# A change to a kernel

A Trainium2 kernel in Tile. Each change is traced through the code before it is run; then its result is given, and at the end why.

## The inputs

From the reference program:

~~~python
D_MODEL = 2048
BATCH = 1
SEQ = 256
DEPTH = 1
N_META = 16
BLOCK_Q = 128
D_MIX = D_MODEL
D_ATTN = D_MIX // 2
D_CONV = D_MIX - D_ATTN
ATTN_HEAD_DIM = 128
N_ATTN_HEADS = D_ATTN // ATTN_HEAD_DIM
CONV_GROUP_DIM = 128
N_CONV_GROUPS = D_CONV // CONV_GROUP_DIM
GROUP_DIM = 128
N_GROUPS = D_MIX // GROUP_DIM
CONV_WIDTH = 3
D_FF = -(-8 * D_MODEL // (3 * 256)) * 256
D_IN = 3 * D_ATTN + 3 * D_CONV + N_ATTN_HEADS
EPS = 1e-6
NEG = -1e30
HEAD_DIM = 128
ATTN_WIDTH = D_MODEL // 2
ATTN_HEADS = ATTN_WIDTH // HEAD_DIM
POOL_WIDTH = D_MODEL // 2
POOL_WINDOWS = (2, 4, 8, 16)
POOL_GROUPS = len(POOL_WINDOWS)
POOL_GROUP_WIDTH = POOL_WIDTH // POOL_GROUPS
DILATED_PATTERNS = ((128, 1), (512, 4), (2048, 16))
SUB_BLOCK = 128
D_FF_2 = 4 * D_MODEL
ROPE_THETA = 10000.0
LN_EPS = 1e-5
DEEPNORM_ALPHA = (2.0 * DEPTH) ** 0.25
DEEPNORM_BETA = (8.0 * DEPTH) ** -0.25
IN_WIDTH = 3 * ATTN_WIDTH + POOL_WIDTH + 2 * D_MODEL
_drawn_inputs = setup_inputs
def setup_inputs(seed=0):
    out = dict(first_inputs(seed))
    for name, value in second_inputs(seed + 1).items():
        if name != "x":
            out[name + "_2"] = value
    return out
def setup_inputs(seed=0):
    import zlib
    import numpy as np
    out = dict(_drawn_inputs(seed))
    spreads = {}
    factors = {'out_gain': 3.715,
     'norm_ffn': 5.068,
     'final_norm': 2.877,
     'pool_scale_2': 4.137,
     'ln_mix_b_2': 2.691,
     'ln_ff_b_2': 2.769}
    for name, (base, spread) in spreads.items():
        noise = np.random.default_rng([zlib.crc32(name.encode()), seed]).standard_normal(out[name].shape)
        drawn = base * np.exp(spread * noise) if base else spread * noise
        out[name] = __import__('jax').numpy.asarray(drawn.astype(out[name].dtype))
    for name, factor in factors.items():
        out[name] = (out[name] * factor).astype(out[name].dtype)
    return out
~~~

## The kernel

This version passes the check below. Parts that the changes do not touch are left out, as marked.

~~~python
import numpy as np
from contextlib import ExitStack
import concourse.bass as bass
import concourse.tile as tile
from concourse import mybir
from concourse._compat import with_exitstack
F32 = mybir.dt.float32
F32R = mybir.dt.float32r
I32 = mybir.dt.int32
AF = mybir.ActivationFunctionType
OP = mybir.AluOpType
AX = mybir.AxisListType
PSUM = bass.MemoryType.PSUM
P = 128
D = 2048
KD = D // P
SEQ = 256
META = 16
T1 = SEQ + META
H = 8
DFF = 5632
DFF2 = 8192
EPS = 1e-6
LN_EPS = 1e-5
NEG = -1e30
SCALE = 128.0 ** -0.5
ALPHA = 2.0 ** 0.25
WINDOWS = (2, 4, 8, 16)
TWO_PI = 2.0 * np.pi
C_NMIX, C_CONV, C_GAIN, C_NFFN, C_NFIN, C_PSC, C_LNG, C_LNB, C_BF, N_PAR = (
# ... lines 31 to 33 left out
def _split_2pi():
    parts, rest = [], TWO_PI
    for _ in range(2):
        e = np.floor(np.log2(rest))
        unit = 2.0 ** (e - 11)
# ... lines 39 to 44 left out
def block_kernel(ctx: ExitStack, tc: tile.TileContext, xT, params, cst, invc, msk, positions,
# ... lines 46 to 48 left out
    UK = 2
    wraw = ctx.enter_context(tc.tile_pool(name="wraw", bufs=4))
    whi = ctx.enter_context(tc.tile_pool(name="whi", bufs=4))
    wlo = ctx.enter_context(tc.tile_pool(name="wlo", bufs=4))
    cp = ctx.enter_context(tc.tile_pool(name="cp", bufs=1))
    act = ctx.enter_context(tc.tile_pool(name="act", bufs=14))
# ... lines 55 to 62 stand in the diff
        return f"{s}_{uid[0]}"
    def big(shape, dt=F32, s="big"):
        return act.tile(shape, dt, tag="act", name=nm(s))
    def small(n=SEQ, s="sm", dt=F32, p=P):
        return sm.tile([p, n], dt, tag="sm", name=nm(s))
    def evac(n=SEQ, s="ev"):
        return ev.tile([P, n], F32, tag="ev", name=nm(s))
    def bank(s="pm"):
        return psm.tile([P, 512], F32, tag="pm", name=nm(s))
# ... lines 72 to 77 stand in the diff
            return S.preload_act_table_set(name)
# ... lines 79 to 113 stand in the diff
        t = evac(s="fb")
        S.copy(t, ps[:, SEQ:])
        V.tensor_add(t, ps[:, :SEQ], t)
        return t
    def split_to(dst, src, n=None):
        S.copy(dst[:, 0], src)
        V.tensor_sub(dst[:, 1], src, dst[:, 0].bitcast(F32))
    def split_scaled(dst, src, g):
        S.activation(dst[:, 0], src, AF.Copy, scale=g)
        V.scalar_tensor_tensor(dst[:, 1], src, g, dst[:, 0].bitcast(F32), op0=OP.mult, op1=OP.subtract)
    def newton_rsqrt(dst, v, n, p=P):
# ... lines 125 to 127 left out
        last = S.activation(r, r, AF.Exp, scale=-0.5)
# ... lines 129 to 131 left out
        V.scalar_tensor_tensor(dst, a, 1.5, r, op0=OP.add, op1=OP.mult)
        return last
    def rsqrt(dst, src, mul, eps, n, p=P):
        v = small(n, "rv", p=p)
        V.tensor_scalar(v, src, mul, eps, op0=OP.mult, op1=OP.add)
        return newton_rsqrt(dst, v, n, p)
    par = cp.tile([P, N_PAR], F32, name="par")
    cs = cp.tile([P, N_CST], F32, name="cs")
    mk = cp.tile([P, N_2], F32, name="mk")
# ... lines 141 to 199 stand in the diff
    V.tensor_copy(ang, pi)
    V.tensor_scalar_mul(ang, ang, cs[:, K_FRQ:K_FRQ + 1])
    MAGIC = 1.5 * 2.0 ** 23
    kk_ = small(s="kk")
    V.tensor_scalar(kk_, ang, float(np.float32(1.0 / TWO_PI)), MAGIC, op0=OP.mult, op1=OP.add)
    V.tensor_scalar_add(kk_, kk_, -MAGIC)
    kh = small(s="kh")
    V.tensor_scalar(kh, kk_, 1.0 / 2048, MAGIC, op0=OP.mult, op1=OP.add)
# ... lines 208 to 210 left out
        for part in (kh, kk_):
# ... lines 212 to 215 left out
    S.activation(cos, ang, AF.Abs)
    V.tensor_scalar(cos, cos, -1.0, float(np.float32(np.pi / 2)), op0=OP.mult, op1=OP.add)
    with tc.issue_after(loaded.ins):
        S.activation(sin, ang, AF.Sin)
        last = S.activation(cos, cos, AF.Sin)
    loaded = tables("natural_log_exp_and_others", last)
    V.tensor_scalar_mul(sin, sin, cs[:, K_SGN:K_SGN + 1])
    for g in range(2):
# ... lines 224 to 293 stand in the diff
        rsqrt(r, pg[:, :SEQ], 1.0 / P, EPS, SEQ)
        V.scalar_tensor_tensor(o, o, par[:, C_GAIN + gi:C_GAIN + gi + 1], r, op0=OP.mult, op1=OP.mult)
        split_to(ys[gi // 4][:, gi % 4], o)
    def heads1():
        for h in range(H):
            ps_ = []
            for i in range(2):
                n = META + (i + 1) * P
                s = side()
                mm(s[:, :n], q1[:, h, i * P:(i + 1) * P], k1[:, h, :n], start=True, stop=False)
                for a in range(2):
                    mm(s[:, :n], sel[:, h], cr[a][:, :n], start=False, stop=(a == 1))
                p = small(T1, "p")[:, :n]
                m0 = M_1 + i * 144
                V.scalar_tensor_tensor(p, s[:, :n], cq[:, i, h:h + 1], mk[:, m0:m0 + n],
                                       op0=OP.add, op1=OP.add)
                mx = tiny.tile([P, 1], F32, tag="t1", name=nm("mx"))
                V.tensor_reduce(mx, p, axis=AX.X, op=OP.max, negate=True)
                l = tiny.tile([P, 1], F32, tag="t1", name=nm("l"))
                S.activation(p, p, AF.Exp, bias=mx, accum_out=l)
                V.reciprocal(l, l)
# ... lines 315 to 321 stand in the diff
                for j in range(i + 1):
                    nc.tensor.transpose(pt[:, j * P:(j + 1) * P], p[:, META + j * P:META + (j + 1) * P], ident)
                nc.tensor.transpose(pt[:META, 2 * P:3 * P], p[:, :META], ident)
                t = small(SEQ, "pT")
# ... lines 326 to 336 stand in the diff
            S.activation(sq, po[:, :SEQ], AF.Square)
# ... lines 338 to 353 stand in the diff
        for f in range(4):
            w = [par[:, C_CONV + j * 8 + g * 4 + f:C_CONV + j * 8 + g * 4 + f + 1] for j in range(3)]
            S.activation(cv[:, f], u[:, f, 0:SEQ], AF.Copy, scale=w[0])
# ... lines 357 to 370 stand in the diff
        else:
            t = evac(s="sq")
            S.activation(t, v, AF.Square)
            V.tensor_add(acc, acc, t)
    def ones_sum(acc):
        p = side()
        mm(p[:, :SEQ], ones, acc, start=True, stop=True)
        return p[:, :SEQ]
    hres = [big([P, 8, SEQ], s="hres") for _ in range(2)]
    hs = []
    nc.gpsimd.dma_start(mk, msk[:, M_2:M_2 + N_2])
    for g in range(4):
        xr = big([P, 4, SEQ], s="xres")
# ... lines 384 to 390 stand in the diff
            hv = hres[j // 8][:, j % 8]
            V.tensor_add(hv, ps[:, :SEQ], t)
# ... lines 393 to 399 stand in the diff
        for g in range(g0, g1):
            gt = big([P, 4, SEQ], s="gt")
            for f, ps in enumerate(ws_group(w_gate, g * 512, hs, KD)):
                t = fold(ps)
                V.tensor_mul(t, t, rs2)
                silu = S.activation(gt[:, f], t, AF.Silu)
            hc = big([P, 4, 2, SEQ], F32R, s="hid")
            hid.append(hc)
            for f, ps in enumerate(ws_group(w_up, g * 512, hs, KD)):
                t = fold(ps)
                V.tensor_mul(t, t, rs2)
                V.tensor_mul(t, t, gt[:, f])
                split_to(hc[:, f], t)
        wd = w_down[g0 * 512:g1 * 512]
        for g in range(4):
            if part == 1:
# ... lines 416 to 422 stand in the diff
                V.tensor_add(t, ps[:, SEQ:], hv)
                V.tensor_add(hv, ps[:, :SEQ], t)
                if part == 1:
                    split_scaled(xc[:, f], hv, par[:, C_NFIN + j:C_NFIN + j + 1])
# ... lines 427 to 481 stand in the diff
        sw = small(s="sw")
        S.copy(sw[0:64], t[64:128])
        S.copy(sw[64:128], t[0:64])
        V.tensor_mul(dst, t, rope[:, a, 0])
        V.tensor_mul(sw, sw, rope[:, a, 1])
        V.tensor_add(dst, dst, sw)
    heads_last = [None]
    def heads2(g, q, k, v):
        for f in range(4):
            ps_ = []
            for i in range(2):
                n = (i + 1) * P
                m0 = i * P
                s = side()
                mm(s[:, :n], q[:, f, i * P:(i + 1) * P], k[:, f, :n], start=True, stop=True)
                s2 = small(s="s2")
                V.tensor_add(s2[:, :n], s[:, :n], mk[:, m0:m0 + n])
                mx = tiny.tile([P, 1], F32, tag="t1", name=nm("mx"))
                V.tensor_reduce(mx, s2[:, :n], axis=AX.X, op=OP.max, negate=True)
                p = small(s="p2")
                with tc.issue_after(loaded.ins):
                    heads_last[0] = S.activation(p[:, :n], s2[:, :n], AF.Exp, bias=mx)
                l = tiny.tile([P, 1], F32, tag="t1", name=nm("l"))
                V.scalar_tensor_tensor(p[:, :n], p[:, :n], 1.0, mk[:, M_CNT - M_2 + m0:M_CNT - M_2 + m0 + n],
                                       op0=OP.mult, op1=OP.mult, accum_out=l)
                V.reciprocal(l, l)
# ... lines 508 to 513 stand in the diff
            nc.tensor.transpose(pt[:, 2 * P:3 * P], ps_[1][:, P:2 * P], ident)
            t0 = small(s="pT0")
            S.copy(t0, pt[:, :2 * P])
            t1 = small(P, "pT1")
            V.tensor_copy(t1, pt[:, 2 * P:3 * P])
            yield
            po = side()
            mm(po[:, :SEQ], v[:, 0, f], t0, start=True, stop=False)
            mm(po[:, P:SEQ], v[:, 1, f], t1, start=False, stop=True)
            d = oa[g][:, f]
# ... lines 524 to 544 stand in the diff
            wh, wl = load_unit(w_in2, k0, UK, 2048 + g * 512)
            for kk in range(UK):
# ... lines 547 to 559 stand in the diff
            V.scalar_tensor_tensor(hv, hv, par[:, C_NFIN + j:C_NFIN + j + 1], rs3a,
# ... lines 561 to 577 stand in the diff
    loaded = tables("natural_log_exp_and_others", last)
    ms = []
    for g in range(4):
        mc = big([P, 4, 2, SEQ], F32R, s="ms")
        ms.append(mc)
        ma = big([P, 4, SEQ], s="ma")
        ga = gates[g // 2][:, g % 2]
        gp = gates[2 + g // 2][:, g % 2]
        for f, ps in enumerate(ws_group(w_ba, g * 512, oa, 8)):
            t = fold(ps)
            V.tensor_mul(ma[:, f], t, ga[:, f])
        for f, ps in enumerate(ws_group(w_bp, g * 512, yp, 8)):
# ... lines 590 to 592 left out
            split_to(mc[:, f], t)
    acc_m = acc
    acc_1, acc_2, m0, d = (rope[:, a // 2, a % 2] for a in range(4))
    def sums(j, hv):
        if j == 0:
            S.copy(acc_1, hv)
            S.activation(acc_2, hv, AF.Square)
            V.tensor_scalar_add(acc_2, acc_2, LN_EPS * D / P)
# ... lines 601 to 613 stand in the diff
        for j in list(range(8, KD)) + list(range(8)):
            hv = hres[j // 8][:, j % 8]
            V.tensor_sub(hv, hv, m0)
            if j < 8:
                sums(j, hv)
            if j % 4 == 3 or j in (1, 5):
                yield
    p_1 = p_2 = None
# ... lines 622 to 628 stand in the diff
            V.tensor_add(t, ps[:, SEQ:], hv)
            V.tensor_add(hv, ps[:, :SEQ], t)
            if j == 0:
                V.tensor_copy(acc_m, hv)
# ... lines 633 to 644 stand in the diff
    var = small(s="var")
    V.scalar_tensor_tensor(var, p_2[:, :SEQ], 1.0 / D, d2, op0=OP.mult, op1=OP.subtract)
    rs4 = rs1[:, :SEQ]
    newton_rsqrt(rs4, var, SEQ)
    x3s = [big([P, 4, 2, SEQ], F32R, s="x3s") for _ in range(4)]
    for j in range(KD):
# ... lines 651 to 663 stand in the diff
    def finish(i):
        mv = tiny.tile([P, 2], F32, tag="mv", name=nm("mv"))
        V.bn_aggr(mv, stats[i].rearrange("p a b -> p (a b)"))
        r = tiny.tile([P, 1], F32, tag="t1", name=nm("r"))
# ... lines 668 to 684 stand in the diff
            hc = big([P, 4, 2, SEQ], F32R, s="hid2")
            hid.append(hc)
            for f, ps in enumerate(ws_group(w_ff1, g * 512, x3s, KD)):
                t = fold(ps)
# ... lines 689 to 694 stand in the diff
                        j = g * 4 + f
                        nc.tensor.transpose(pt[:, f * P:(f + 1) * P],
                                            hres[j // 8][:, j % 8, i * P:(i + 1) * P], ident)
                    S.activation(res[i][:, g], pt, AF.Copy, scale=ALPHA)
        if part == 1:
            lng = big([P, D], s="lng")
            nc.gpsimd.dma_start(lng, bass.AP(tensor=ln_g.tensor, offset=ln_g.offset, ap=[[0, P], [1, D]]))
            lnb = big([P, D], s="lnb")
            nc.gpsimd.dma_start(lnb, bass.AP(tensor=ln_b.tensor, offset=ln_b.offset, ap=[[0, P], [1, D]]))
        for g in range(4):
            po = [bank() for _ in range(2)]
            end = []
            def products(i, k0, wh, wl):
# ... lines 708 to 716 stand in the diff
                    end.append((k0, wh, wl))
                    continue
                for i in range(2):
                    products(i, k0, wh, wl)
            for i in range(2):
                for unit in end:
                    products(i, *unit)
# ... lines 724 to 728 left out
def _constants():
# ... lines 730 to 749 left out
    invc = np.stack([(1.0 / np.minimum(t, w)).astype(np.float32) for w in WINDOWS])
    return c, m, invc
def kernel(**inputs):
# ... lines 753 to 757 left out
    params = np.zeros((P, N_PAR), np.float32)
# ... lines 759 to 768 left out
    cst, msk, invc = _constants()
# ... lines 770 to 782 left out
    args = [nc.dram_tensor(n, v.shape, mybir.dt.from_np(v.dtype), kind="ExternalInput").ap()
            for n, v in arrays.items()]
    args.append(nc.dram_tensor("out_0", (SEQ, D), F32, kind="ExternalOutput").ap())
# ... lines 786 to 789 left out
~~~

## The check

Each version is built for the chip and then run in the instruction-level simulator with its race detector on. The run must end, and the outputs must be finite and agree with the reference within bounds. A version can fail by a data race, a semaphore race, a deadlock, NaN or inf, wrong values, a read of memory that it has not written, or a refusal by the build. The simulator fills memory that was never written with NaN and refuses most reads of bytes that still belong to an earlier tile. Tile gives a tile its slot at its first write; tiles of one tag take their slots in the order in which the code first writes them, while other ready work may be reordered; a deadlock over slots is found when the kernel is built.

## Change 1, to the kernel above

~~~diff
--- before.py
+++ after.py
@@ -55,8 +55,8 @@
     sm = ctx.enter_context(tc.tile_pool(name="sm", bufs=15))
     ev = ctx.enter_context(tc.tile_pool(name="ev", bufs=6))
     tiny = ctx.enter_context(tc.tile_pool(name="tiny", bufs=8))
-    psm = ctx.enter_context(tc.tile_pool(name="psm", bufs=5, space=PSUM))
-    pss = ctx.enter_context(tc.tile_pool(name="pss", bufs=3, space=PSUM))
+    psm = ctx.enter_context(tc.tile_pool(name="psm", bufs=6, space=PSUM))
+    pss = ctx.enter_context(tc.tile_pool(name="pss", bufs=2, space=PSUM))
     uid = [0]
     def nm(s):
         uid[0] += 1
@@ -72,6 +72,7 @@
     def side(s="ps"):
         return pss.tile([P, 512], F32, tag="ps", name=nm(s))
     mm = nc.tensor.matmul
+    END = object()
     V, S, G = nc.vector, nc.scalar, nc.gpsimd
     def tables(name, after=None):
         if after is None:
@@ -79,35 +80,50 @@
         with tc.issue_after(after.ins):
             return S.preload_act_table_set(name)
     loaded = tables("natural_log_exp_and_others")
-    def load_unit(w, k0, nk, c0, n=512):
+    lanes = ([], [])
+    newest = [None]
+    def product(*a, **k):
+        newest[0] = mm(*a, **k)
+    def tick():
+        for lane in lanes:
+            while lane:
+                with tc.issue_after(newest[0].ins):
+                    if next(lane[0], END) is not END:
+                        break
+                    lane.pop(0)
+    def drain():
+        while any(lanes):
+            tick()
+    def load_unit(w, k0, nk, c0, n=512, apart=False):
         r = wraw.tile([P, nk, n], F32, tag="wr", name=nm("wr"))
-        nc.sync.dma_start(r, w[k0 * P:(k0 + nk) * P, c0:c0 + n].rearrange("(k p) f -> p k f", p=P))
         h = whi.tile([P, nk, n], F32R, tag="wh", name=nm("wh"))
-        S.copy(h, r)
         lo = wlo.tile([P, nk, n], F32R, tag="wl", name=nm("wl"))
-        V.tensor_sub(lo, r, h.bitcast(F32))
+        src = w[k0 * P:(k0 + nk) * P, c0:c0 + n].rearrange("(k p) f -> p k f", p=P)
+        for k in ([slice(i, i + 1) for i in range(nk)] if apart else [slice(0, nk)]):
+            nc.sync.dma_start(r[:, k], src[:, k])
+            S.copy(h[:, k], r[:, k])
+            V.tensor_sub(lo[:, k], r[:, k], h[:, k].bitcast(F32))
         return h, lo
-    def ws_group(w, c0, xs, K, nf=4, between=None, stagger=False):
-        ps = [bank() for _ in range(nf)]
+    def ws_group(w, c0, xs, K, stagger=0):
+        ps = [bank() for _ in range(4)]
         def products(f, k0, wh, wl):
             for kk in range(UK):
                 k = k0 + kk
                 x = xs[k // 4][:, k % 4]
                 s = slice(f * P, (f + 1) * P)
-                mm(ps[f], wh[:, kk, s], x.rearrange("p a t -> p (a t)"), start=(k == 0), stop=False)
-                mm(ps[f][:, :SEQ], wl[:, kk, s], x[:, 0], start=False, stop=(k == K - 1))
-        tail = []
+                product(ps[f], wh[:, kk, s], x.rearrange("p a t -> p (a t)"), start=(k == 0), stop=False)
+                product(ps[f][:, :SEQ], wl[:, kk, s], x[:, 0], start=False, stop=(k == K - 1))
+        end = []
         for k0 in range(0, K, UK):
-            wh, wl = load_unit(w, k0, UK, c0, nf * P)
-            if stagger and k0 >= K - 3 * UK:
-                tail.append((k0, wh, wl))
+            wh, wl = load_unit(w, k0, UK, c0)
+            if k0 >= K - stagger * UK:
+                end.append((k0, wh, wl))
                 continue
-            for f in range(nf):
+            for f in range(4):
                 products(f, k0, wh, wl)
-            if between is not None:
-                between()
-        for f in range(nf if tail else 0):
-            for unit in tail:
+            tick()
+        for f in range(4 if end else 0):
+            for unit in end:
                 products(f, *unit)
         return ps
     def fold(ps):
@@ -141,59 +157,82 @@
     ident = cs[:, K_ID:K_ID + P]
     ones = cs[:, K_ONE:K_ONE + P]
     xs1 = []
-    nc.sync.dma_start(par, params)
-    for c in range(4):
-        xr = big([P, 4, T1], s="xr")
+    sums1 = []
+    made1 = []
+    xr0 = big([P, 4, T1], s="xr")
+    def fetch_x(xr, c, k, n):
+        src = xT[(4 * c + k) * P:(4 * c + k + n) * P, :].rearrange("(k p) t -> p k t", p=P)
+        nc.sync.dma_start(xr[:, k:k + n], src)
+    def load_x(c):
         if c == 0:
-            for k in range(0, 4, 2):
-                nc.sync.dma_start(xr[:, k:k + 2], xT[k * P:(k + 2) * P, :].rearrange("(k p) t -> p k t", p=P))
+            xr = xr0
+            fetch_x(xr, c, 2, 2)
         else:
-            S.dma_start(xr, xT[c * 512:(c + 1) * 512, :].rearrange("(k p) t -> p k t", p=P))
+            xr = big([P, 4, T1], s="xr")
+            fetch_x(xr, c, 0, 4)
         xc = big([P, 4, 2, T1], F32R, s="xs")
         for k in range(4):
             split_scaled(xc[:, k], xr[:, k], par[:, C_NMIX + 4 * c + k:C_NMIX + 4 * c + k + 1])
         xs1.append(xc)
+        sq = big([P, 4, T1], s="sq")
+        made = G.tensor_mul(sq, xr, xr)
+        made1.append(made)
         if c == 0:
-            sq0 = big([P, 4, T1], s="sq")
-            made = G.tensor_mul(sq0, xr, xr)
+            sums1.append(sq)
             with tc.issue_after(made.ins):
                 nc.gpsimd.dma_start(cs, cst)
                 nc.gpsimd.dma_start(mk[:, :N_1], msk[:, M_1:M_1 + N_1])
         else:
-            sq = big([P, 4, T1], s="sq")
-            G.tensor_mul(sq, xr, xr)
-            (V if c == 3 else G).tensor_add(sq0, sq0, sq)
-    ssq = small(T1, "ssq")
-    V.tensor_reduce(ssq, sq0.rearrange("p k t -> p t k"), axis=AX.X, op=OP.add)
+            G.tensor_add(sums1[0], sums1[0], sq)
+    nc.sync.dma_start(par, params)
+    fetch_x(xr0, 0, 0, 2)
     rs1 = cp.tile([P, T1], F32, name="rs1")
     acc = cp.tile([P, SEQ], F32, name="acc")
     rope = cp.tile([P, 2, 2, SEQ], F32, name="rope")
-    pq = side()
-    mm(pq[:, :T1], ones, ssq, start=True, stop=True)
-    last = rsqrt(rs1, pq[:, :T1], 1.0 / D, EPS, T1)
-    def ws1_group(c0, t0, between=None):
+    def norm1():
+        yield
+        for h in (2, 1):
+            G.tensor_add(sums1[0][:, :h], sums1[0][:, :h], sums1[0][:, h:2 * h])
+        yield
+        yield
+        pq = side()
+        mm(pq[:, :T1], ones, sums1[0][:, 0], start=True, stop=True)
+        last1.append(rsqrt(rs1, pq[:, :T1], 1.0 / D, EPS, T1))
+    last1 = []
+    def ws1_group(c0, t0, first=False):
         n = T1 - t0
         ps = [bank() for _ in range(4)]
         for k0 in range(0, KD, UK):
-            wh, wl = load_unit(w_in, k0, UK, c0)
+            wh, wl = load_unit(w_in, k0, UK, c0, apart=first and k0 == 0)
+            if first and k0 // UK in (0, 2, 3):
+                load_x(len(xs1))
+            if first and k0 == 0:
+                load_x(1)
             for f in range(4):
                 for kk in range(UK):
                     k = k0 + kk
                     s = slice(f * P, (f + 1) * P)
                     xh, xl = xs1[k // 4][:, k % 4, 0, t0:], xs1[k // 4][:, k % 4, 1, t0:]
-                    mm(ps[f][:, :n], wh[:, kk, s], xh, start=(k == 0), stop=False)
-                    mm(ps[f][:, :n], wh[:, kk, s], xl, start=False, stop=False)
-                    mm(ps[f][:, :n], wl[:, kk, s], xh, start=False, stop=(k == KD - 1))
-            if between is not None:
-                between()
+                    product(ps[f][:, :n], wh[:, kk, s], xh, start=(k == 0), stop=False)
+                    product(ps[f][:, :n], wh[:, kk, s], xl, start=False, stop=False)
+                    product(ps[f][:, :n], wl[:, kk, s], xh, start=False, stop=(k == KD - 1))
+            if first and k0 == 12:
+                lanes[0].append(norm1())
+            tick()
         return ps
     q1 = big([P, H, SEQ], s="q1")
     k1 = big([P, H, T1], s="k1")
+    def scale_q():
+        for h in range(H):
+            V.tensor_mul(q1[:, h], q1[:, h], rs1[:, META:])
+            if h % 2:
+                yield
     for g in range(2):
-        for f, ps in enumerate(ws1_group(g * 512, META)):
-            V.scalar_tensor_tensor(q1[:, g * 4 + f], ps[:, :SEQ], SCALE, rs1[:, META:],
-                                   op0=OP.mult, op1=OP.mult)
-    loaded = tables("trig_and_small", last)
+        for f, ps in enumerate(ws1_group(g * 512, META, first=(g == 0))):
+            S.activation(q1[:, g * 4 + f], ps[:, :SEQ], AF.Copy, scale=SCALE)
+    drain()
+    lanes[1].append(scale_q())
+    loaded = tables("trig_and_small", last1[0])
     pi = small(SEQ, "pi", I32)
     nc.gpsimd.dma_start(pi, bass.AP(tensor=positions.tensor, offset=positions.offset, ap=[[0, P], [1, SEQ]]))
     ang = small(s="ang")
@@ -224,70 +263,78 @@
         for f, ps in enumerate(ws1_group(1024 + g * 512, 0)):
             V.tensor_mul(k1[:, g * 4 + f], ps[:, :T1], rs1)
     wfr = tiny.tile([P, KD, H], F32, tag="wfr", name="wfr", bufs=1)
-    nc.gpsimd.dma_start(wfr, w_in[:, 6144:6152].rearrange("(k p) f -> p k f", p=P))
+    with tc.issue_after(made1[0].ins):
+        nc.gpsimd.dma_start(wfr, w_in[:, 6144:6152].rearrange("(k p) f -> p k f", p=P))
     wf = big([P, KD, P], F32R, s="wf")
     G.memset(wf.bitcast(F32), 0.0)
-    S.copy(wf[:, :, 0:H], wfr)
-    V.tensor_sub(wf[:, :, 32:32 + H], wfr, wf[:, :, 0:H].bitcast(F32))
-    pf = side()
-    for k in range(KD):
-        for a in range(2):
-            mm(pf[:, :T1], wf[:, k], xs1[k // 4][:, k % 4, a], start=(k == 0 and a == 0),
-               stop=(k == KD - 1 and a == 1))
-    f0 = small(T1, "f0", p=H)
-    S.copy(f0, pf[32:32 + H, :T1])
-    f1 = small(T1, "f1", p=H)
-    V.tensor_add(f1, pf[0:H, :T1], f0)
-    V.tensor_mul(f1, f1, rs1[0:H])
-    V.tensor_scalar_add(f1, f1, par[0:H, C_BF:C_BF + 1])
-    fe = small(T1, "fe", p=H)
-    S.activation(fe, f1, AF.Abs)
-    S.activation(fe, fe, AF.Exp, scale=-1.0)
-    fz = small(T1, "fz", p=H)
-    V.tensor_scalar_add(fz, fe, 2.0)
-    V.reciprocal(fz, fz)
-    V.tensor_mul(fz, fz, fe)
-    fz2 = small(T1, "fz2", p=H)
-    V.tensor_mul(fz2, fz, fz)
-    fp = small(T1, "fp", p=H)
-    V.tensor_scalar_mul(fp, fz2, 1.0 / 17)
-    for n in (15, 13, 11, 9, 7, 5, 3):
-        V.scalar_tensor_tensor(fp, fp, 1.0 / n, fz2, op0=OP.add, op1=OP.mult)
-    V.scalar_tensor_tensor(fp, fp, 1.0, fz, op0=OP.add, op1=OP.mult)
-    V.tensor_scalar_mul(fp, fp, 2.0)
-    lf = small(T1, "lf", p=H)
-    V.scalar_tensor_tensor(lf, f1, 0.0, fp, op0=OP.min, op1=OP.subtract)
-    cc = small(T1, "cc", p=H)
-    one8 = small(T1, "one8", p=H)
-    V.memset(one8, 1.0)
-    V.tensor_tensor_scan(cc, one8, lf, 0.0, op0=OP.mult, op1=OP.add)
-    cr = [small(T1, "cr", F32R, p=H) for _ in range(2)]
-    S.activation(cr[0], cc, AF.Copy, scale=-1.0)
-    V.scalar_tensor_tensor(cr[1], cc, -1.0, cr[0].bitcast(F32), op0=OP.mult, op1=OP.subtract)
+    cr = []
     sel = big([H, H, P], F32R, s="sel")
     v1m = cp.tile([META, H, P], F32, name="v1m")
-    S.copy(sel, ident[0:H, 0:H].unsqueeze(2).to_broadcast([H, H, P]))
     cq = cp.tile([P, 2, H], F32, name="cq")
-    for i in range(2):
+    def forget():
+        S.copy(wf[:, :, 0:H], wfr)
+        V.tensor_sub(wf[:, :, 32:32 + H], wfr, wf[:, :, 0:H].bitcast(F32))
+        S.copy(sel, ident[0:H, 0:H].unsqueeze(2).to_broadcast([H, H, P]))
+        yield
+        pf = side()
+        for k in range(KD):
+            for a in range(2):
+                mm(pf[:, :T1], wf[:, k], xs1[k // 4][:, k % 4, a], start=(k == 0 and a == 0),
+                   stop=(k == KD - 1 and a == 1))
+        yield
+        f0 = small(T1, "f0", p=H)
+        S.copy(f0, pf[32:32 + H, :T1])
+        f1 = small(T1, "f1", p=H)
+        V.tensor_add(f1, pf[0:H, :T1], f0)
+        V.tensor_mul(f1, f1, rs1[0:H])
+        V.tensor_scalar_add(f1, f1, par[0:H, C_BF:C_BF + 1])
+        fe = small(T1, "fe", p=H)
+        S.activation(fe, f1, AF.Abs)
+        S.activation(fe, fe, AF.Exp, scale=-1.0)
+        fz = small(T1, "fz", p=H)
+        V.tensor_scalar_add(fz, fe, 2.0)
+        V.reciprocal(fz, fz)
+        V.tensor_mul(fz, fz, fe)
+        fz2 = small(T1, "fz2", p=H)
+        V.tensor_mul(fz2, fz, fz)
+        fp = small(T1, "fp", p=H)
+        V.tensor_scalar_mul(fp, fz2, 1.0 / 17)
+        for n in (15, 13, 11, 9, 7, 5, 3):
+            V.scalar_tensor_tensor(fp, fp, 1.0 / n, fz2, op0=OP.add, op1=OP.mult)
+        V.scalar_tensor_tensor(fp, fp, 1.0, fz, op0=OP.add, op1=OP.mult)
+        V.tensor_scalar_mul(fp, fp, 2.0)
+        lf = small(T1, "lf", p=H)
+        V.scalar_tensor_tensor(lf, f1, 0.0, fp, op0=OP.min, op1=OP.subtract)
+        cc = small(T1, "cc", p=H)
+        one8 = small(T1, "one8", p=H)
+        V.memset(one8, 1.0)
+        V.tensor_tensor_scan(cc, one8, lf, 0.0, op0=OP.mult, op1=OP.add)
+        cr.extend(small(T1, "cr", F32R, p=H) for _ in range(2))
+        S.activation(cr[0], cc, AF.Copy, scale=-1.0)
+        V.scalar_tensor_tensor(cr[1], cc, -1.0, cr[0].bitcast(F32), op0=OP.mult, op1=OP.subtract)
+        for _ in range(8):
+            yield
+        for i in range(2):
+            pt = side()
+            nc.tensor.transpose(pt[:, :H], cc[:, META + i * P:META + (i + 1) * P], ident[0:H, 0:H])
+            V.tensor_copy(cq[:, i], pt[:, :H])
+    lanes[0].append(forget())
+    v1 = big([P, 2, H, P], s="v1")
+    def turn_v(h, vT):
+        yield
         pt = side()
-        nc.tensor.transpose(pt[:, :H], cc[:, META + i * P:META + (i + 1) * P], ident[0:H, 0:H])
-        V.tensor_copy(cq[:, i], pt[:, :H])
-    v1 = big([P, 2, H, P], s="v1")
+        nc.tensor.transpose(pt[:, 0:P], vT[:, META:META + P], ident)
+        nc.tensor.transpose(pt[:, P:2 * P], vT[:, META + P:], ident)
+        nc.tensor.transpose(pt[:META, 2 * P:3 * P], vT[:, 0:META], ident)
+        S.copy(v1[:, :, h], pt[:, :2 * P].rearrange("p (a d) -> p a d", a=2))
+        V.tensor_copy(v1m[:, h], pt[:META, 2 * P:3 * P])
     for g in range(2):
         for f, ps in enumerate(ws1_group(2048 + g * 512, 0)):
-            h = g * 4 + f
             vT = evac(T1, "vT")
             V.tensor_mul(vT, ps[:, :T1], rs1)
-            pt = side()
-            nc.tensor.transpose(pt[:, 0:P], vT[:, META:META + P], ident)
-            nc.tensor.transpose(pt[:, P:2 * P], vT[:, META + P:], ident)
-            nc.tensor.transpose(pt[:META, 2 * P:3 * P], vT[:, 0:META], ident)
-            S.copy(v1[:, :, h], pt[:, :2 * P].rearrange("p (a d) -> p a d", a=2))
-            V.tensor_copy(v1m[:, h], pt[:META, 2 * P:3 * P])
-    ys = [None] * 4
+            lanes[1].append(turn_v(g * 4 + f, vT))
+    ys = [big([P, 4, 2, SEQ], F32R, s="ys") for _ in range(4)]
     def group_norm(o, sq, gi):
-        if ys[gi // 4] is None:
-            ys[gi // 4] = big([P, 4, 2, SEQ], F32R, s="ys")
         pg = side()
         mm(pg[:, :SEQ], ones, sq, start=True, stop=True)
         r = small(s="grs")
@@ -315,7 +362,8 @@
                 V.tensor_scalar_mul(p, p, l)
                 ps_.append(p)
             yield
-            po = side()
+            yield
+            turned = []
             for i in range(2):
                 p = ps_[i]
                 pt = side()
@@ -326,11 +374,15 @@
                 S.copy(t[:, :(i + 1) * P], pt[:, :(i + 1) * P])
                 tm = small(P, "pTm")
                 V.tensor_copy(tm[:META], pt[:META, 2 * P:3 * P])
+                turned.append((t, tm))
+            yield
+            po = side()
+            for i in range(2):
+                t, tm = turned[i]
                 o = po[:, i * P:(i + 1) * P]
                 for j in range(i + 1):
                     mm(o, v1[:, j, h], t[:, j * P:(j + 1) * P], start=(j == 0), stop=False)
                 mm(o, v1m[:, h], tm[:META], start=False, stop=True)
-            yield
             o = small(s="o1")
             S.copy(o, po[:, :SEQ])
             sq = small(s="sq1")
@@ -338,16 +390,17 @@
             yield
             group_norm(o, sq, h)
             yield
-    side_work = heads1()
-    def step():
-        next(side_work, None)
+    lanes[0].append(heads1())
+    def conv_norm(o, sq, gi):
+        group_norm(o, sq, gi)
+        yield
     T2 = SEQ + 2
     for g in range(2):
         gu = big([P, 2, 4, T2], s="gu")
         gc, u = gu[:, 0], gu[:, 1]
-        for f, ps in enumerate(ws1_group(4096 + g * 512, META - 2, step)):
+        for f, ps in enumerate(ws1_group(4096 + g * 512, META - 2)):
             V.tensor_mul(gc[:, f], ps[:, :T2], rs1[:, META - 2:])
-        for f, ps in enumerate(ws1_group(5120 + g * 512, META - 2, step)):
+        for f, ps in enumerate(ws1_group(5120 + g * 512, META - 2)):
             V.tensor_mul(u[:, f], ps[:, :T2], rs1[:, META - 2:])
             V.tensor_mul(u[:, f], u[:, f], gc[:, f])
         cv = gc[:, :, :SEQ]
@@ -357,14 +410,12 @@
             V.scalar_tensor_tensor(cv[:, f], u[:, f, 1:SEQ + 1], w[1], cv[:, f], op0=OP.mult, op1=OP.add)
             V.scalar_tensor_tensor(cv[:, f], u[:, f, 2:SEQ + 2], w[2], cv[:, f], op0=OP.mult, op1=OP.add)
             V.tensor_mul(cv[:, f], cv[:, f], rs1[:, META:])
-        for f, ps in enumerate(ws1_group(3072 + g * 512, META, step)):
-            o = evac(s="oc")
+        for f, ps in enumerate(ws1_group(3072 + g * 512, META)):
+            o = small(s="oc")
             V.tensor_mul(o, ps[:, :SEQ], cv[:, f])
             sq = small(s="sqc")
             S.activation(sq, o, AF.Square)
-            group_norm(o, sq, H + g * 4 + f)
-    for _ in side_work:
-        pass
+            lanes[1].append(conv_norm(o, sq, H + g * 4 + f))
     def sum_sq(acc, v, j):
         if j == 0:
             S.activation(acc, v, AF.Square)
@@ -384,7 +435,7 @@
         nc.sync.dma_start(xr, xT[g * 512:(g + 1) * 512, META:].rearrange("(k p) t -> p k t", p=P))
         hc = big([P, 4, 2, SEQ], F32R, s="hs")
         hs.append(hc)
-        for f, ps in enumerate(ws_group(w_out, g * 512, ys, KD, stagger=(g == 3))):
+        for f, ps in enumerate(ws_group(w_out, g * 512, ys, KD, stagger=3 * (g == 3))):
             j = g * 4 + f
             t = evac(s="wo")
             V.tensor_add(t, ps[:, SEQ:], xr[:, f])
@@ -393,7 +444,11 @@
             split_scaled(hc[:, f], hv, par[:, C_NFFN + j:C_NFFN + j + 1])
             sum_sq(acc, hv, j)
     rs2 = rs1[:, :SEQ]
-    rsqrt(rs2, ones_sum(acc), 1.0 / D, EPS, SEQ)
+    def norm2():
+        yield
+        yield
+        rsqrt(rs2, ones_sum(acc), 1.0 / D, EPS, SEQ)
+    lanes[1].append(norm2())
     x2s = []
     for part, (g0, g1) in enumerate(((0, 6), (6, 11))):
         hid = []
@@ -416,7 +471,7 @@
                 xc = big([P, 4, 2, SEQ], F32R, s="x2s")
                 x2s.append(xc)
             for f, ps in enumerate(ws_group(wd, g * 512, hid, 4 * (g1 - g0),
-                                                 stagger=(part == 1 and g == 3))):
+                                                 stagger=3 * (part == 1 and g == 3))):
                 j = g * 4 + f
                 hv = hres[j // 8][:, j % 8]
                 t = evac(s="wd")
@@ -427,55 +482,70 @@
                     sum_sq(acc, hv, j)
     loaded = tables("natural_log_exp_and_others", silu)
     rs3 = cp.tile([P, SEQ], F32, name="rs3")
-    rsqrt(rs3, ones_sum(acc), 1.0 / D, EPS, SEQ)
     rs3a = cp.tile([P, SEQ], F32, name="rs3a")
-    V.tensor_scalar_mul(rs3a, rs3, ALPHA)
-    pr = side()
-    for i in range(2):
-        mm(pr[:, i:i + 1], acc[:, i * P:(i + 1) * P], ones[:, 0:1], start=True, stop=True)
     rs3t = cp.tile([P, 2], F32, name="rs3t")
-    rsqrt(rs3t, pr[:, 0:2], 1.0 / D, EPS, 2)
-    for a in range(2):
-        V.tensor_mul(rope[:, 1, a], rope[:, 0, a], rs3)
-    for a in range(2):
-        V.tensor_scalar_mul(rope[:, 0, a], rope[:, 1, a], SCALE)
+    def norm3():
+        yield
+        yield
+        rsqrt(rs3, ones_sum(acc), 1.0 / D, EPS, SEQ)
+        yield
+        V.tensor_scalar_mul(rs3a, rs3, ALPHA)
+        pr = side()
+        for i in range(2):
+            mm(pr[:, i:i + 1], acc[:, i * P:(i + 1) * P], ones[:, 0:1], start=True, stop=True)
+        rsqrt(rs3t, pr[:, 0:2], 1.0 / D, EPS, 2)
+        yield
+        for a in range(2):
+            V.tensor_mul(rope[:, 1, a], rope[:, 0, a], rs3)
+        yield
+        for a in range(2):
+            V.tensor_scalar_mul(rope[:, 0, a], rope[:, 1, a], SCALE)
+    lanes[1].append(norm3())
     yp = [big([P, 4, 2, SEQ], F32R, s="yp") for _ in range(2)]
+    pr_ = big([P, 4, 2, 256], s="pr")
+    nc.sync.dma_start(pr_, w_pool.rearrange("g (k p) f -> p g k f", p=P))
+    ph = big([P, 4, 2, 256], F32R, s="ph")
+    S.copy(ph, pr_)
+    plo = big([P, 4, 2, 256], F32R, s="plo")
+    V.tensor_sub(plo, pr_, ph.bitcast(F32))
+    def pool(pg, u):
+        run = u
+        shift_ = 1
+        while shift_ < WINDOWS[pg]:
+            nx = big([P, 2, SEQ], s="run")
+            S.copy(nx[:, :, :shift_], run[:, :, :shift_])
+            V.tensor_add(nx[:, :, shift_:], run[:, :, shift_:], run[:, :, :SEQ - shift_])
+            run = nx
+            shift_ *= 2
+        iv = small(s="iv")
+        nc.gpsimd.dma_start(iv, bass.AP(tensor=invc.tensor, offset=invc.offset + pg * SEQ, ap=[[0, P], [1, SEQ]]))
+        yield
+        pl = big([P, 2, 2, SEQ], F32R, s="pl")
+        for a in range(2):
+            t = small(s="plt")
+            V.tensor_mul(t, run[:, a], iv)
+            V.tensor_sub(t, t, u[:, a])
+            split_to(pl[:, a], t)
+        yield
+        yield
+        yield
+        for o in range(2):
+            ps2 = side()
+            s = slice(o * P, (o + 1) * P)
+            for a in range(2):
+                mm(ps2, ph[:, pg, a, s], pl[:, a].rearrange("p a t -> p (a t)"), start=(a == 0), stop=False)
+                mm(ps2[:, :SEQ], plo[:, pg, a, s], pl[:, a, 0], start=False, stop=(a == 1))
+            j = pg * 2 + o
+            t = fold(ps2)
+            split_scaled(yp[j // 4][:, j % 4], t, par[:, C_PSC + j:C_PSC + j + 1])
     for g in range(2):
         for f, ps in enumerate(ws_group(w_in2, 3072 + g * 512, x2s, KD)):
             if f % 2 == 0:
                 u = big([P, 2, SEQ], s="u2")
             t = fold(ps)
             V.tensor_mul(u[:, f % 2], t, rs3)
-            if f % 2 == 0:
-                continue
-            pg = g * 2 + f // 2
-            w = WINDOWS[pg]
-            run = u
-            step_ = 1
-            while step_ < w:
-                nx = big([P, 2, SEQ], s="run")
-                S.copy(nx[:, :, :step_], run[:, :, :step_])
-                V.tensor_add(nx[:, :, step_:], run[:, :, step_:], run[:, :, :SEQ - step_])
-                run = nx
-                step_ *= 2
-            iv = small(s="iv")
-            nc.gpsimd.dma_start(iv, bass.AP(tensor=invc.tensor, offset=invc.offset + pg * SEQ, ap=[[0, P], [1, SEQ]]))
-            pl = big([P, 2, 2, SEQ], F32R, s="pl")
-            for a in range(2):
-                t = small(s="plt")
-                V.tensor_mul(t, run[:, a], iv)
-                V.tensor_sub(t, t, u[:, a])
-                split_to(pl[:, a], t)
-            wh, wl = load_unit(w_pool[pg], 0, 2, 0, 256)
-            for o in range(2):
-                ps2 = side()
-                s = slice(o * P, (o + 1) * P)
-                for a in range(2):
-                    mm(ps2, wh[:, a, s], pl[:, a].rearrange("p a t -> p (a t)"), start=(a == 0), stop=False)
-                    mm(ps2[:, :SEQ], wl[:, a, s], pl[:, a, 0], start=False, stop=(a == 1))
-                j = pg * 2 + o
-                t = fold(ps2)
-                split_scaled(yp[j // 4][:, j % 4], t, par[:, C_PSC + j:C_PSC + j + 1])
+            if f % 2:
+                lanes[0].append(pool(g * 2 + f // 2, u))
     oa = [big([P, 4, 2, SEQ], F32R, s="oa") for _ in range(2)]
     def rotary(dst, ps, a):
         t = fold(ps)
@@ -508,6 +578,7 @@
                 V.tensor_scalar_mul(p[:, :n], p[:, :n], l)
                 ps_.append(p)
             yield
+            yield
             pt = side()
             nc.tensor.transpose(pt[:, 0:P], ps_[0][:, 0:P], ident)
             nc.tensor.transpose(pt[:, P:2 * P], ps_[1][:, 0:P], ident)
@@ -524,21 +595,13 @@
             S.copy(d[:, 0], po[:, :SEQ])
             V.tensor_sub(d[:, 1], po[:, :SEQ], d[:, 0].bitcast(F32))
             yield
-    work = []
-    def step2():
-        while work:
-            try:
-                next(work[0])
-                return
-            except StopIteration:
-                work.pop(0)
     for g in range(2):
         qk = big([P, 2, 4, SEQ], s="qk2")
         q, k = qk[:, 0], qk[:, 1]
         v = big([P, 2, 4, P], s="v2")
-        for f, ps in enumerate(ws_group(w_in2, g * 512, x2s, KD, between=step2)):
+        for f, ps in enumerate(ws_group(w_in2, g * 512, x2s, KD)):
             rotary(q[:, f], ps, 0)
-        for f, ps in enumerate(ws_group(w_in2, 1024 + g * 512, x2s, KD, between=step2)):
+        for f, ps in enumerate(ws_group(w_in2, 1024 + g * 512, x2s, KD)):
             rotary(k[:, f], ps, 1)
         pv = [bank() for _ in range(2)]
         for k0 in range(0, KD, UK):
@@ -547,13 +610,13 @@
                 kq = k0 + kk
                 for i in range(2):
                     x = x2s[kq // 4][:, kq % 4, :, i * P:(i + 1) * P]
-                    mm(pv[i], x[:, 0], wh[:, kk], start=(kq == 0), stop=False)
-                    mm(pv[i], x[:, 0], wl[:, kk], start=False, stop=False)
-                    mm(pv[i], x[:, 1], wh[:, kk], start=False, stop=(kq == KD - 1))
-            step2()
+                    product(pv[i], x[:, 0], wh[:, kk], start=(kq == 0), stop=False)
+                    product(pv[i], x[:, 0], wl[:, kk], start=False, stop=False)
+                    product(pv[i], x[:, 1], wh[:, kk], start=False, stop=(kq == KD - 1))
+            tick()
         for i in range(2):
             S.activation(v[:, i].rearrange("p h d -> p (h d)"), pv[i], AF.Copy, scale=rs3t[:, i:i + 1])
-        work.append(heads2(g, q, k, v))
+        lanes[0].append(heads2(g, q, k, v))
     def residual():
         for j in range(KD):
             hv = hres[j // 8][:, j % 8]
@@ -561,17 +624,16 @@
                                    op0=OP.mult, op1=OP.mult)
             if j % 2:
                 yield
-    work.append(residual())
+    lanes[1].append(residual())
     gates = []
     for g in range(8):
         if g % 2 == 0:
             gt = big([P, 2, 4, SEQ], s="gates")
             gates.append(gt)
-        for f, ps in enumerate(ws_group(w_in2, 4096 + g * 512, x2s, KD, between=step2)):
+        for f, ps in enumerate(ws_group(w_in2, 4096 + g * 512, x2s, KD)):
             t = fold(ps)
             V.tensor_mul(gt[:, g % 2, f], t, rs3)
-    while work:
-        step2()
+    drain()
     with tc.issue_after(heads_last[0].ins):
         for gt in gates:
             last = S.activation(gt, gt, AF.Sigmoid)
@@ -601,13 +663,14 @@
             return
         t = evac(s="sq")
         S.activation(t, hv, AF.Square)
-        if j < KD - 1:
+        if j < KD - 2:
             V.tensor_add(acc_1, acc_1, hv)
             V.tensor_add(acc_2, acc_2, t)
-        else:
-            for p, v, a in ((p_1, hv, acc_1), (p_2, t, acc_2)):
+            return
+        for p, v, a in ((p_1, hv, acc_1), (p_2, t, acc_2)):
+            if j == KD - 2:
                 mm(p[:, :SEQ], ones, a, start=True, stop=False)
-                mm(p[:, :SEQ], ones, v, start=False, stop=True)
+            mm(p[:, :SEQ], ones, v, start=False, stop=(j == KD - 1))
     def shift():
         S.activation(m0, ones_sum(acc_m), AF.Copy, scale=1.0 / (8 * P))
         yield
@@ -622,7 +685,7 @@
     for g in range(4):
         if g == 3:
             p_1, p_2 = side(), side()
-        for f, ps in enumerate(ws_group(w_out2, g * 512, ms, KD, between=step2, stagger=(g == 3))):
+        for f, ps in enumerate(ws_group(w_out2, g * 512, ms, KD, stagger=3 * (g == 3))):
             j = g * 4 + f
             hv = hres[j // 8][:, j % 8]
             t = evac(s="w2")
@@ -633,12 +696,11 @@
             elif j < 8:
                 V.tensor_add(acc_m, acc_m, hv)
             if j == 7:
-                work.append(shift())
+                lanes[0].append(shift())
             elif j > 7:
                 sums(j, hv)
         if g == 2:
-            while work:
-                step2()
+            drain()
     S.activation(d, p_1[:, :SEQ], AF.Copy, scale=1.0 / D)
     d2 = small(s="d2")
     S.activation(d2, p_1[:, :SEQ], AF.Square, scale=1.0 / D)
@@ -651,13 +713,10 @@
         hv = hres[j // 8][:, j % 8]
         gj, bj = par[:, C_LNG + j:C_LNG + j + 1], par[:, C_LNB + j:C_LNB + j + 1]
         x = x3s[j // 4][:, j % 4]
-        V.tensor_sub(hv, hv, d)
+        (V if j < 3 else G).tensor_sub(hv, hv, d)
         V.scalar_tensor_tensor(hv, hv, gj, rs4, op0=OP.mult, op1=OP.mult)
         S.activation(x[:, 0], hv, AF.Identity, bias=bj)
         V.scalar_tensor_tensor(x[:, 1], hv, bj, x[:, 0].bitcast(F32), op0=OP.add, op1=OP.subtract)
-    for j in range(KD):
-        hv = hres[j // 8][:, j % 8]
-        S.activation(hv, hv, AF.Identity, bias=par[:, C_LNB + j:C_LNB + j + 1])
     res = [big([P, 4, 512], s="res") for _ in range(2)]
     lng = lnb = None
     stats = [cp.tile([P, 4, 6], F32, name=f"st{i}") for i in range(2)]
@@ -668,17 +727,17 @@
         rsqrt(r, mv[:, 1:2], 1.0, LN_EPS, 1)
         b = tiny.tile([P, 1], F32, tag="t1", name=nm("b"))
         V.scalar_tensor_tensor(b, mv[:, 0:1], -1.0, r, op0=OP.mult, op1=OP.mult)
-        for g in (3, 0, 1, 2):
+        for g in (3, 2, 0, 1):
             y = res[i][:, g]
             s = slice(g * 512, (g + 1) * 512)
-            if g == 3:
+            if g == 3 or (g == 2 and i == 0):
                 S.activation(y, y, AF.Identity, scale=r, bias=b)
                 G.tensor_mul(y, y, lng[:, s])
                 G.tensor_add(y, y, lnb[:, s])
             else:
                 V.scalar_tensor_tensor(y, y, mv[:, 0:1], lng[:, s], op0=OP.subtract, op1=OP.mult)
                 V.scalar_tensor_tensor(y, y, r, lnb[:, s], op0=OP.mult, op1=OP.add)
-            nc.sync.dma_start(out[i * P:(i + 1) * P, s], y)
+            (S if g >= 2 else nc.sync).dma_start(out[i * P:(i + 1) * P, s], y)
     for part in range(2):
         hid = []
         for g in range(part * 8, part * 8 + 8):
@@ -689,6 +748,9 @@
                 V.scalar_tensor_tensor(t, t, 0.0, t, op0=OP.max, op1=OP.mult)
                 split_to(hc[:, f], t)
             if part == 0 and g < 4:
+                for j in range(g * 4, g * 4 + 4):
+                    hv = hres[j // 8][:, j % 8]
+                    S.activation(hv, hv, AF.Identity, bias=par[:, C_LNB + j:C_LNB + j + 1])
                 for i in range(2):
                     pt = side()
                     for f in range(4):
@@ -708,9 +770,9 @@
                 for kk in range(UK):
                     k = k0 + kk
                     x = hid[k // 4][:, k % 4, :, i * P:(i + 1) * P]
-                    mm(po[i], x[:, 0], wh[:, kk], start=(k == 0), stop=False)
-                    mm(po[i], x[:, 0], wl[:, kk], start=False, stop=False)
-                    mm(po[i], x[:, 1], wh[:, kk], start=False, stop=(k == 31))
+                    product(po[i], x[:, 0], wh[:, kk], start=(k == 0), stop=False)
+                    product(po[i], x[:, 0], wl[:, kk], start=False, stop=False)
+                    product(po[i], x[:, 1], wh[:, kk], start=False, stop=(k == 31))
             for k0 in range(0, 32, UK):
                 wh, wl = load_unit(w_ff2, part * 32 + k0, UK, g * 512)
                 if part == 1 and g == 3 and k0 >= 32 - 4 * UK:
~~~

### Trace

1. Hunks in order.
   - PSUM pools: `psm` 5→6, `pss` 3→2.
   - `END`, `lanes`, `product`, `tick`, `drain` are new. `load_unit` gains `apart`; `ws_group` loses `nf` and `between`, and `stagger` becomes a count.
   - Input loads move into `load_x`, the first norm into `norm1`, q scaling into `scale_q`.
   - `forget`, `turn_v`, `conv_norm` become lane work. `heads1` gets new yields, and `oc` moves from tag `ev` to `sm`.
   - `norm2`, `norm3`, `pool` become lane work, with one pool-weight load (`pr_`, `ph`, `plo`). `heads2` gets a yield and `residual` moves to lane 1.
   - `sums` closes over j=14 and 15. `G.tensor_sub` is used in the x3s loop, the beta add moves, and `finish` is reordered with ACT DMAs.

2. PSUM banks: 6+2=8, one 2 KiB bank each, which is all eight banks the Trainium skill gives on its PSUM page. `ws_group` holds 4 of 6.

3. Can two `side()` slots deadlock? Each lane step takes a side tile and reads it in the same step: `pq`, `pg`, `po`, `ps2`, `pr`. In `heads1`, `po = side()` now comes after both `pt` tiles are read. The one tile held over a yield is `pf` (tick 2 to tick 3 of the first v group); lane 1 is empty then, since `scale_q` ends in the k groups. `p_1, p_2` take both slots at j=14, but `drain()` after g==2 has emptied the lanes. At most two are live.

4. First group. k0=0 runs `load_x(0)` and `load_x(1)`; k0=4 runs `load_x(2)`; k0=6 runs `load_x(3)`. Products read `xs1[1]` from k0=4, `xs1[2]` from k0=8, `xs1[3]` from k0=12, each already appended. `xr0` gets chunks 0–1 from the early fetch and 2–3 in `load_x(0)`. With `apart`, slices 0 and 1 cover both k of the unit.

5. `norm1` is appended at k0=12. Tick 12 yields; tick 14 folds [0:2]+=[2:4], then [0:1]+=[1:2]; two ticks of the second group later, `pq` and `rs1` are written. Is `rs1` read earlier? The q evacuation now uses only `SCALE`; `drain()` precedes `last1[0]`, and `scale_q` runs in k-group ticks. Could `newest[0]` be None in `tick`? The lanes are empty until k0=12, so the body is not entered.

6. `forget` has 1+1+8=10 yields and ends on tick 11 of the 16 v ticks, so `cr` and `cq` exist before `heads1` is appended. `wf` is memset and `wfr` loaded before its first step. `turn_v` needs one tick more than its count: 5 ticks per four heads. The second four finish on conv tick 5; head 4 first reads its `v1` at tick 24. Four `vT` fit six `ev` slots.

7. Does `heads1` end before `mk` is overwritten? Its final loop, `for _ in side_work`, is gone. Yields per head: after scores, a second one, after the transposes, after `sq`, after the norm, making 5. Eight heads take 40 ticks, with END on tick 41; the conv section gives 6×8=48. So `nc.gpsimd.dma_start(mk, msk[:, M_2:...])` follows every `mk` read in code order, and Tile orders the write after the reads.

8. Are `ys` tiles written before `w_out` reads them, with no drain between? The last four `conv_norm` entries run one per tick, in ticks 1–4 of the first `w_out` group. They write `ys[3]`, which is first read at k=12, in unit k0=12 after six ticks. `ys[2]` is finished during conv g=1, and `ys[0]`, `ys[1]` by tick 40. All writes precede reads in code order, so the dependency is seen.

9. Tag `sm`, 15 slots, now also holding `oc`. After the conv g=0 evacuation (tick 24) head 4 has done its fourth step, with `o1`, `sq1` live. Add four `oc`, four `sqc` and two `cr`: 12. Tick 25 runs the head's norm: `sq1` dies at the matmul (11), then `rv` makes 12, and Newton follows. Some lines of `newton_rsqrt` are left out; the printed ones show `r`, `a`, `dst`. That gives 11+`rv`+`r`+`a`+`dst`=15 even if `rv` were kept. This fits exactly. Next ticks: one conv pair dies per tick while a new head adds two `p`. At the g=1 evacuation `heads1` is over.

10. Tag `act`, 14 slots. Start: twelve input tiles, `q1`, `k1` make 14, and `xr`/`sq` tiles are released before `wf`. Conv g=1: 4 xs, `q1`, `k1`, `sel`, `v1`, 3 ys, `gu` =12. Pool stage: `hres` 2, `x2s` 4, `ph`, `plo`, `yp[0]`, the old `pl`, two `u` =12, and the `run` chain needs two at once, 14, each link releasing its predecessor. `pool` takes four ticks net, so pools 2 and 3 end by tick 17 from pool 1's start in the q group's numbering, before `v` is written. Gates: 2+4+2+2+4=14 once `heads2` (16 ticks) has ended; `gates[1]` comes after 24. Final: x3s 4, res 2, hid 8 =14 after `hres` dies at g=3. No count exceeds 14.

11. Correction to step 10: `pool` 1 spans the end of the second 3072 group and tick 1 of the q group; pools 2 and 3 then end at q tick 5 and k tick 1. The conclusion about `v` stands.

12. `norm2` runs on its third tick in the gate group, before the first `rs2` use. `norm3` writes `rs3` at tick 3 and `rope` at ticks 5 and 6; `fold`·`rs3` follows tick 8, and `rotary` comes after 24. `residual` changes `hres` in lane 1 and nobody else touches it before the drain.

13. `sums`: at j=14 the accumulators (0..13) open with start=True, v14 is added, and j=15 stops. `p_1` and `p_2` are different banks, so neither start clears the other, as the Trainium skill's PSUM page requires. `shift` has 7 yields and finishes within the eight ticks before `sums(8)`.

14. Legality. `G.tensor_sub(hv, hv, d)` has `d` in `rope`, SBUF, so GpSimd's PSUM bar is not met. `pr_` is a plain load; g and k strides are 65536 and 32768 elements. The moved beta add covers j=0..15 over g=0..3, before the matching transposes, and the x3s loop has already read `hv`. In `finish`, `S.dma_start` is a plain HWDGE issue, and `scale=r, bias=b` is formed as before for g==3.

15. Weighing: nothing fails on the printed lines. The riskiest access is `ys[3]` read by `w_out` without a drain, closed by one `conv_norm` per tick before unit k0=12. Remaining doubt is the full `sm` count and left-out lines. A pass is expected.

Verdict before the run: it passes the check (chance of passing: 82 in 100).

### Result

The version passed the check.

## Why change 1 passed

A near version read memory that it had not written, or went out of bounds:

~~~text
RuntimeError: Attempt to read data for sbuf tensor rs1_106 (id: 12) accessed memory that's uninitialized
~~~

From that version to this one (the hunks that bear on the fault; 13 others are left out):

~~~diff
--- before.py
+++ after.py
@@ -216,9 +223,14 @@
     q1 = big([P, H, SEQ], s="q1")
     k1 = big([P, H, T1], s="k1")
+    def scale_q():
+        for h in range(H):
+            V.tensor_mul(q1[:, h], q1[:, h], rs1[:, META:])
+            if h % 2:
+                yield
     for g in range(2):
         for f, ps in enumerate(ws1_group(g * 512, META, first=(g == 0))):
-            V.scalar_tensor_tensor(q1[:, g * 4 + f], ps[:, :SEQ], SCALE, rs1[:, META:],
-                                   op0=OP.mult, op1=OP.mult)
+            S.activation(q1[:, g * 4 + f], ps[:, :SEQ], AF.Copy, scale=SCALE)
     drain()
+    lanes[1].append(scale_q())
     loaded = tables("trig_and_small", last1[0])
     pi = small(SEQ, "pi", I32)
~~~

The riskiest place is `rs1`. `norm1` is appended to `lanes[0]` at `k0 == 12` of the first q group, and only two `tick()` calls remain in that group. The first stops at its first `yield`; the second does the two folds. `rsqrt(rs1, ...)` runs in the fourth call, the second tick of the next q group. Any use of `rs1` in the evacuation of the first `ws1_group`, before the second group's products, therefore precedes its writer in code order, and Tile's dependencies follow that order.

In this version the evacuation is `S.activation(q1[:, g * 4 + f], ps[:, :SEQ], AF.Copy, scale=SCALE)`, without `rs1`. The scaling moved into `scale_q`, appended after `drain()`, which follows the fourth call. The k evacuations also come later.

The near version evacuated with `V.scalar_tensor_tensor(..., SCALE, rs1[:, META:], ...)` for g=0, before the write. The simulator named exactly that tensor: `rs1_106 ... uninitialized`. The message does not name the instruction; this read is the likely one, being the first in code order. The rule, that a tile must be written in code order before it is read, comes from the code and the message. The old kernel was protected because `last = rsqrt(rs1, ...)` stood before the q groups.

On a chip. No chip run of this version is shown, and a pass in the simulator leaves that open.

The trace in hindsight. The forecast was right. Step 5 decided it: it places the `rs1` write two ticks into the second group and sees that the q evacuation uses only `SCALE`. Step 10 is false where it says pools end "by tick 17 from pool 1's start in the q group's numbering": tick 17 counts from pool 0's start, in the second 3072 group; in the q group's numbering it is tick 9, the first k tick. Step 11 gives the right ticks. The other recounted figures hold: 41 of 48 conv ticks for `heads1`, `ys[3]` finished in ticks 1–4 against six. Step 9's full count of 15 rested on left-out lines of `newton_rsqrt`; the pass settles that the build found no slot deadlock.

To carry over. When a statistic is moved into a generator advanced by ticks, count the ticks between its append and each consumer in code order. A consumer emitted before the writing step reads unwritten memory if nothing has written that tile before.
